# A change to a kernel

A Trainium2 kernel in raw Bass. Each change is traced through the code before it is run; then its result is given, and at the end why.

## The inputs

From the reference program:

~~~python
D_MODEL = 1024
BATCH = 1
SEQ = 256
DEPTH = 2
N_MIXERS = 3
CHUNK = 64
D_FF = 2816
LN_EPS = 1e-5
NORM_EPS = 1e-6
DN_ALPHA = (2 * DEPTH) ** 0.25
DN_BETA = (8 * DEPTH) ** -0.25
GLA_HEADS = 4
GLA_DK = D_MODEL // (2 * GLA_HEADS)
GLA_DV = D_MODEL // GLA_HEADS
GLA_KEY = GLA_HEADS * GLA_DK
GLA_VAL = GLA_HEADS * GLA_DV
GLA_RANK = 16
GLA_TAU = 16.0
GLA_SPLITS = (GLA_KEY, GLA_KEY, GLA_VAL, GLA_VAL, GLA_RANK)
RET_HEADS = 4
RET_DK = D_MODEL // RET_HEADS
RET_DV = 2 * D_MODEL // RET_HEADS
RET_KEY = RET_HEADS * RET_DK
RET_VAL = RET_HEADS * RET_DV
RET_SPLITS = (RET_KEY, RET_KEY, RET_VAL, RET_VAL)
ROPE_BASE = 10000.0
SSD_INNER = 2 * D_MODEL
SSD_HEADDIM = 64
SSD_HEADS = SSD_INNER // SSD_HEADDIM
SSD_GROUPS = 4
SSD_HPG = SSD_HEADS // SSD_GROUPS
SSD_STATE = 128
SSD_CONV = 4
SSD_CONV_DIM = SSD_INNER + 2 * SSD_GROUPS * SSD_STATE
SSD_SPLITS = (SSD_INNER, SSD_CONV_DIM, SSD_HEADS)
N_LAYERS_A = len(range(0, DEPTH, N_MIXERS))
DEPTH_2 = 1
HEAD_DIM = 64
def setup_inputs(seed=0):
    out = dict(first_inputs(seed))
    for name, value in second_inputs(seed + 1).items():
        if name != "x":
            out[name + "_2"] = value
    return out
def setup_inputs(seed=0):
    import zlib
    import numpy as np
    out = dict(_drawn_inputs(seed))
    spreads = {}
    factors = {'gla_b_gate': 5.616,
     'gla_norm_g': 8.0,
     'ret_norm_g': 24.624,
     'b_forget_2': 64.0,
     'ln1_b_2': 2.925,
     'ln2_b_2': 2.869}
    for name, (base, spread) in spreads.items():
        noise = np.random.default_rng([zlib.crc32(name.encode()), seed]).standard_normal(out[name].shape)
        drawn = base * np.exp(spread * noise) if base else spread * noise
        out[name] = __import__('jax').numpy.asarray(drawn.astype(out[name].dtype))
    for name, factor in factors.items():
        out[name] = (out[name] * factor).astype(out[name].dtype)
    return out
~~~

## The kernel

This version passes the check below. Parts that the changes do not touch are left out, as marked.

~~~python
from contextlib import ExitStack
import concourse.bass as bass
import numpy as np
from concourse import mybir
F32 = mybir.dt.float32
F32R = mybir.dt.float32r
U32 = mybir.dt.uint32
ALU = mybir.AluOpType
ACT = mybir.ActivationFunctionType
AX_X = mybir.AxisListType.X
P = 128
D = 1024
TOK = 256
TB = TOK // P
KC = D // P
NCOL = 512
TILE = 2048
POOL_COLS = 1024
RING = 3
# ... lines 20 to 22 left out
GLA_HEADS, GLA_DK, GLA_DV, GLA_RANK, GLA_TAU = 4, 128, 256, 16, 16.0
CHUNK = 64
RET_HEADS, RET_DK, RET_DV = 4, 256, 512
HEADS, HEAD_DIM = 8, 64
IDX_HEADS = 16
# ... lines 28 to 53 left out
def build(nc, io):
    ctx = ExitStack()
    with ctx:
        def sb(name, shape, dt=F32, where=ctx):
            return where.enter_context(nc.sbuf_tensor(name, shape, dt))
        def sem(name):
            return ctx.enter_context(nc.semaphore(name))
# ... lines 61 to 86 left out
        ident, tri, later_of, ones = (cst[:, i, :] for i in range(4))
        squares = sb("squares", [P, D])
        bank = ctx.enter_context(nc.psum_tensor("psum", [P, 8, NCOL], F32))
        acc = bank[:, 0:4, :]
# ... lines 91 to 99 left out
        with ExitStack() as ph:
            g_qT = sb("gla_qT", [P, GLA_HEADS, TOK], F32, ph)
            g_kT = sb("gla_kT", [P, GLA_HEADS, TOK], F32, ph)
            g_v = sb("gla_v", [P, TB, D], F32, ph)
            g_r = sb("gla_r", [P, TB, D], F32, ph)
# ... lines 105 to 116 stand in the diff
            g_wg = sb("gla_w_gate", [P, GLA_DK], F32, ph)
# ... lines 118 to 125 stand in the diff
            r_g = sb("ret_g", [P, TB, 2 * D], F32, ph)
            r_rot = sb("ret_rot", [P, 2, 2, 2, TOK], F32, ph)
            r_after = r_rot[:, :, :, :, :].rearrange("p a b c t -> p (a b c t)")
            r_s = r_after[:, 0:RET_HEADS * CAUSAL].rearrange("p (h c) -> p h c", h=RET_HEADS)
# ... lines 130 to 182 left out
        pair_free = [sem("pair_free0"), sem("pair_free1")]
# ... lines 184 to 190 left out
        var_ready, rstd_ready = sem("var_ready"), sem("rstd_ready")
# ... lines 192 to 197 left out
        half_ready, wide_copied, last_gate_summed = sem("half_ready"), sem("wide_copied"), sem("last_gate_summed")
        dve_step, pool_step, act_step = sem("dve_step"), sem("pool_step"), sem("act_step")
        out_stored = sem("out_stored")
        gla_loaded, ret_loaded, att_loaded = sem("gla_loaded"), sem("ret_loaded"), sem("att_loaded")
# ... lines 202 to 210 stand in the diff
        rs_hi, rs_split, v_split = sem("rs_hi"), sem("rs_split"), sem("v_split")
        ret_o, ret_normed = sem("ret_o"), sem("ret_normed")
        unit_copied = sem("unit_copied")
        small_ready, small_copied = sem("small_ready"), sem("small_copied")
# ... lines 215 to 227 left out
        pairs = [work[:, 0:2, :], work[:, 2:4, :]]
        quarter_pair = [pairs[0], pairs[0], pairs[1], pairs[0]]
        ret_hi = lambda c: r_hi2[:, c:c + 2, :] if c < KC else x_hi[:, c - KC:c - KC + 2, :]
        block_acc = lambda tb: acc[:, 2 * tb:2 * tb + 2, :]
# ... lines 232 to 258 left out
        def _(sp):
# ... lines 260 to 267 left out
            with sp.Fori(0, rounds) as i:
                for n in range(RING, 2 * RING):
                    src = io["weights"][bass.ds(sp.snap(i * RING + n), 1)].rearrange("a p n -> (a p) n")
                    sp.wait_ge(lo_split, i * RING + (n - RING + 1))
                    sp.dma_start(raw[:, n % RING, :], src).then_inc(weight_loaded[n % RING], 16)
# ... lines 273 to 282 left out
        def _(pool):
            step = [0]
            def link(ins):
                step[0] += 1
                ins.then_inc(pool_step, 1)
                pool.wait_ge(pool_step, step[0])
# ... lines 289 to 295 left out
            def split_lo_piece(n, ln):
                s = slot_of(n)
                pool.wait_ge(piece_hi, ln)
                nc.gpsimd.tensor_tensor(w_lo[:, s, 0:POOL_COLS], raw[:, s, 0:POOL_COLS], w_hi[:, s, 0:POOL_COLS].bitcast(F32),
                                        ALU.subtract).then_inc(piece_split, 1)
            def load_rows(ln):
                for j in range(2):
                    pool.dma_start(ln_rows[:, j, :], io["ln_rows"][2 * (ln - 1) + j:2 * (ln - 1) + j + 1, :]
                                   .to_broadcast([P, D])).then_inc(rows_loaded, 16)
# ... lines 305 to 363 left out
        def _(act):
            step = [0]
            def link(ins):
                step[0] += 1
                ins.then_inc(act_step, 1)
                act.wait_ge(act_step, step[0])
            def split_hi(n, i=0, first_piece=False):
                if n >= N_TILES:
                    return
                s = slot_of(n)
                act.wait_ge(weight_loaded[s], i * 16 + 16 * (n // RING + 1))
                if n >= RING:
                    act.wait_ge(weights_used, i * RING + (n - RING + 1))
                if first_piece:
                    nc.scalar.activation(w_hi[:, s, 0:POOL_COLS], raw[:, s, 0:POOL_COLS], ACT.Copy).then_inc(piece_hi, 1)
                whole = slice(POOL_COLS if first_piece else 0, 2 * D)
                nc.scalar.activation(w_hi[:, s, whole], raw[:, s, whole], ACT.Copy).then_inc(hi_split, 1)
# ... lines 381 to 390 left out
            def layer_norm(ln, end):
                for tb in range(TB):
                    act.wait_ge(mean_ready, 2 * (ln - 1) + tb + 1)
                    link(nc.scalar.activation(squares[:, :], xn[:, tb, :], ACT.Square, bias=scaled_mean[:, tb:tb + 1],
                                              scale=D ** -0.5, accum_out=variance[:, tb:tb + 1]))
# ... lines 396 to 407 left out
            def ffn(n0, f):
# ... lines 409 to 412 left out
                def hidden_hi(j, slot, src, i=0):
                    nc.scalar.activation(hid_hi[:, 2 * slot:2 * slot + 2, :], src, ACT.Copy).then_inc(hid_hi_done, 1)
# ... lines 415 to 428 left out
                def summed_step(j, i=0):
# ... lines 430 to 434 left out
                    for at, banks in halves_of(j):
                        nc.scalar.activation(gate_up[:, at:at + 2, :], against_lo(banks), ACT.Copy).then_inc(against_lo_copied, 1)
# ... lines 437 to 447 left out
            def against_lo_half(what, half, n, banks, out, scale=1.0):
# ... lines 449 to 452 left out
                nc.scalar.activation(out, against_lo(banks), ACT.Copy, scale=scale).then_inc(wide_copied, 1)
            def unit(n, u, out, func=ACT.Copy, scale=1.0):
                split_hi(n + 3)
                act.wait_ge(weights_used, n + 2)
                src = pairs[u % 2]
                ins = nc.scalar.activation(out, src, func, scale=scale)
                ins.then_inc(pair_free[u % 2], 1)
                split_hi(n + 4)
            def quarters_hi(n):
                for k in range(4):
                    cols = slice(k * NCOL, (k + 1) * NCOL)
                    act.wait_ge(half_loaded[n] if k < 2 else weight_loaded[n], 16)
                    nc.scalar.activation(w_hi[:, n, cols], raw[:, n, cols], ACT.Copy).then_inc(first_hi if k < 3 else hi_split, 1)
            act.dma_start(ident, io["constants"][:, 0, :]).then_inc(ident_loaded, 16)
# ... lines 467 to 470 left out
            rows_hi("x", 1, block_acc(1))
            split_hi(2)
            ffn(N_FFN0, 0)
            for dst, name in ((g_tail, "gla_w_low"), (g_wg, "gla_w_gate"), (g_bg, "gla_b_gate"),
                              (g_cst, "gla_constants")):
# ... lines 476 to 480 left out
            nc.scalar.activation(g_tail_parts[:, :, :], g_tail[:, :, :], ACT.Copy).then_inc(tail_hi_done, 1)
            unit(n, 0, g_v[:, :, 0:512])
            act.wait_ge(low_ready, 1)
            nc.scalar.activation(g_low[:, :], acc[:, 0, 0:TOK], ACT.Copy).then_inc(low_copied, 1)
            flat = lambda t: t.rearrange("p h t -> p (h t)")
            unit(n + 2, 1, g_v[:, :, 512:1024])
            act.wait_ge(naz_ready, 1)
            link(nc.scalar.activation(g_t[:, :, :], g_t[:, :, :], ACT.Exp))
# ... lines 489 to 502 stand in the diff
                    last = nc.scalar.activation(x_hi[:, 4 * b + half:4 * b + 4:2, tb * P:(tb + 1) * P],
                                                pairs[b][:, tb, :].rearrange("p (c t) -> p c t", c=4)[:, half::2, :],
                                                ACT.Copy, scale=g_gain[:, half:half + 1])
                last.then_inc(turned_hi, 1)
            def gate_copied(u):
                act.wait_ge(pair_free[u % 2], u // 2 + 1)
                act.sem_inc(unit_copied, 1)
            def square_sums(tb):
                for h in range(GLA_HEADS):
                    act.wait_ge(gla_o, 2 * tb + h // 2 + 1)
                    src = acc[:, 2 * tb + h // 2, (h % 2) * GLA_DV:(h % 2 + 1) * GLA_DV]
                    link(nc.scalar.activation(g_junk[:, :], src, ACT.Square,
                                              accum_out=g_ss[:, 4 * tb + h:4 * tb + h + 1]))
                act.sem_inc(var_ready, 1)
            act.wait_ge(weights_used, n + 10)
# ... lines 518 to 531 stand in the diff
            for j in range(2):
                split_hi(N_GLA_OUT + j + 3)
            layer_norm(2, N_FFN1)
            ffn(N_FFN1, 1)
# ... lines 536 to 550 left out
            act.dma_start(r_gain, io["ret_gain"].to_broadcast([P, RET_DV])).then_inc(ret_loaded, 16)
            for u in range(5, 8):
                unit(n, u, r_v[:, :, (u - 4) * 512:(u - 3) * 512])
                n += 2
                if u == 6:
                    act.wait_ge(rs_decayed, RET_HEADS)
                    nc.scalar.activation(s_hi, r_s, ACT.Copy).then_inc(rs_hi, 1)
            def quarter_hi(h):
                for b in range(2):
                    act.wait_ge(turned, turns["ret"] + 2 * h + b + 1)
                    nc.scalar.activation(ret_hi(4 * h + 2 * b), two(quarter_pair[h][:, b, :]), ACT.Copy).then_inc(turned_hi, 1)
            for u in range(8, 12):
# ... lines 563 to 566 left out
                nc.scalar.activation(r_g[:, :, (u - 8) * 512:(u - 7) * 512], pairs[u % 2], ACT.Silu).then_inc(pair_free[u % 2], 1)
                act.wait_ge(pair_free[u % 2], ret_count(u))
# ... lines 569 to 581 left out
            act.dma_start(a_bf[:, :], io["b_forget"].to_broadcast([P, HEADS])).then_inc(att_loaded, 16)
            layer_norm(6, N_SEC)
            n = N_SEC
            def part(u, out, scale=1.0, mid=None):
# ... lines 586 to 589 left out
                nc.scalar.activation(out, pairs[u % 2], ACT.Copy, scale=scale).then_inc(pair_free[u % 2], 1)
# ... lines 591 to 604 left out
            def copy_sums():
                act.wait_ge(cum_f, 1)
                nc.scalar.activation(a_c[:, :, :], acc[:, 1, 0:TB * HEADS].rearrange("p (t h) -> p t h", t=TB), ACT.Copy)
                nc.scalar.activation(a_cT[:, 0, :], acc[0:HEAD_DIM + HEADS, 0, 0:TOK], ACT.Copy, scale=-1.0).then_inc(cT_copied, 1)
# ... lines 609 to 615 left out
            def pt_copy(br, heads):
                for h in heads:
                    act.wait_ge(p_turned, 8 * br + h + 1)
                    nc.scalar.activation(a_pt[:, h, :], acc[:, h % 4, 0:CAUSAL], ACT.Copy).then_inc(pt_act, 1)
            def out_hi(br):
                act.wait_ge(o_ready, br + 1)
                nc.scalar.activation(as_pair(a_oh[:, 4 * br:4 * br + 4, :]), acc[:, 0:2, :], ACT.Copy).then_inc(o_hi_done, 1)
            def stick_abs(r):
                rows = slice(4 * r, 4 * r + 4)
                act.wait_ge(sb_masked, r + 1)
                link(nc.scalar.activation(a_pt[:, rows, :], a_p[:, rows, :], ACT.Abs))
            def stick_small(r):
                rows = slice(4 * r, 4 * r + 4)
                link(nc.scalar.activation(a_pt[:, rows, :], a_pt[:, rows, :], ACT.Exp, scale=-1.0))
            def stick_ln(r):
                rows = slice(4 * r, 4 * r + 4)
# ... lines 632 to 637 left out
            def stick_exp(r):
                rows = slice(4 * r, 4 * r + 4)
# ... lines 640 to 659 left out
            rows = HEAD_DIM + IDX_HEADS + HEADS
# ... lines 661 to 769 left out
        def _(dve):
# ... lines 771 to 775 left out
            def link(ins):
                dve.wait_ge(dve_step, mark(ins))
# ... lines 778 to 796 left out
            def layer_norm(ln, end, scale):
                dve.wait_ge(rows_loaded, 32 * ln)
                for tb in range(TB):
# ... lines 800 to 836 left out
                    elif ln < 8 and tb == 1:
                        dve.wait_ge(hi_split, end + 2)
# ... lines 839 to 861 left out
            def ffn(n0, f):
                j0 = f * FFN_STEPS
                def hidden(j, up, i=0):
                    dve.wait_ge(silu_done, i * 3 + j + 1)
                    nc.vector.tensor_tensor(hid[:, 0:2, :], silu_g[:, :, :], up, ALU.mult).then_inc(hid_done, 1)
                def hidden_lo(j, slot, src, i=0):
                    dve.wait_ge(hid_hi_done, i * 3 + j + 1)
                    nc.vector.tensor_tensor(hid_lo[:, 2 * slot:2 * slot + 2, :], src,
                                            hid_hi[:, 2 * slot:2 * slot + 2, :].bitcast(F32),
                                            ALU.subtract).then_inc(hid_ready, 1)
# ... lines 872 to 884 left out
                def summed_step(j, i=0):
# ... lines 886 to 889 left out
                    for part, (at, banks) in enumerate(halves_of(j)):
                        dve.wait_ge(against_lo_copied, i * 6 + 2 * summed_before(f, j) + part + 1)
                        nc.vector.tensor_tensor(gate_up[:, at:at + 2, :], against_hi(banks), gate_up[:, at:at + 2, :],
                                                ALU.add).then_inc(up_summed if at else gate_summed, 1)
# ... lines 894 to 904 left out
            def quarters_lo(n):
                for k in range(4):
                    cols = slice(k * NCOL, (k + 1) * NCOL)
                    dve.wait_ge(first_hi if k < 3 else hi_split, 3 * n + k + 1 if k < 3 else n + 1)
                    nc.vector.tensor_tensor(w_lo[:, n, cols], raw[:, n, cols], w_hi[:, n, cols].bitcast(F32),
                                            ALU.subtract).then_inc(first_lo if k < 3 else lo_split, 1)
            nc.vector.memset(squares[:, 0:P], 1.0).then_inc(warm_ready, 1)
            rows_lo("x", 0, block_acc(0), (0,))
            quarters_lo(0)
            rows_lo("x", 0, block_acc(0), (1,))
            quarters_lo(1)
            rows_lo("x", 1, block_acc(1))
# ... lines 917 to 920 left out
            def tail_lo(lo, whole, hi, count):
                dve.wait_ge(tail_hi_done, count)
                nc.vector.tensor_tensor(lo[:, :, :], whole[:, :, :], hi[:, :, :].bitcast(F32), ALU.subtract).then_inc(tail_ready, 1)
            dve.wait_ge(gla_loaded, 16 * 5)
            dve.wait_ge(tail_hi_done, 1)
            second = lambda t: t.rearrange("p c (h s r) -> p (c h) s r", s=2, r=GLA_RANK)[:, :, 1, :]
            nc.vector.tensor_tensor(second(g_tail_parts[:, :, :]), second(g_tail[:, :, :]), second(g_tail_parts[:, :, :]).bitcast(F32),
# ... lines 928 to 934 stand in the diff
                last = nc.vector.tensor_scalar(g_z[:, h, :], acc[:, h, 0:TOK], g_bg[:, h:h + 1], None, ALU.add)
            link(last)
            nc.vector.scalar_tensor_tensor(out=g_t[:, :, :], in0=g_z[:, :, :], scalar=-1.0, in1=g_z[:, :, :],
                                           op0=ALU.mult, op1=ALU.min).then_inc(naz_ready, 1)
            split_lo(n + 6)
            dve.wait_ge(ln1p_ready, 1)
# ... lines 941 to 979 stand in the diff
                head = lambda h: (slice(h * GLA_DV, (h + 1) * GLA_DV), acc[:, 2 * tb + h // 2, (h % 2) * GLA_DV:(h % 2 + 1) * GLA_DV],
                                  rstd[:, 4 * tb + h:4 * tb + h + 1])
                for h in range(2, 4):
                    cols, src, root = head(h)
                    last = nc.vector.tensor_scalar(g_v[:, tb, cols], src, root, None, ALU.mult)
                mark(last)
                dve.wait_ge(unit_copied, 1)
                for h in range(2):
                    cols, src, root = head(h)
                    last = nc.vector.scalar_tensor_tensor(out=g_v[:, tb, cols], in0=src, scalar=root, in1=g_r[:, tb, cols],
                                                          op0=ALU.mult, op1=ALU.mult)
                last.then_inc(mixed, 1)
            def gated_rest():
                dve.wait_ge(dve_step, step[0])
                dve.wait_ge(unit_copied, 2)
                for tb in range(TB):
                    cols = slice(2 * GLA_DV, 4 * GLA_DV)
                    nc.vector.tensor_tensor(g_v[:, tb, cols], g_v[:, tb, cols], g_r[:, tb, cols], ALU.mult).then_inc(mixed, 1)
            def gained_lo(tb, b):
                dve.wait_ge(turned_hi, turns["gla"] + 2 * b + tb + 1)
                for half in range(2):
                    part = lambda t: t[:, 4 * b + half:4 * b + 4:2, tb * P:(tb + 1) * P]
                    last = nc.vector.scalar_tensor_tensor(
# ... lines 1003 to 1018 stand in the diff
            for j in range(2):
                split_lo(N_GLA_OUT + j + 3)
            layer_norm(2, N_FFN1, 1.0)
# ... lines 1022 to 1025 left out
            def values_lo(u, copied):
                dve.wait_ge(pair_free[u % 2], copied)
                cols = slice(max(u - 4, 0) * NCOL, (max(u - 4, 0) + 1) * NCOL)
                nc.vector.tensor_tensor(v_lo[:, :, cols], pairs[u % 2], r_v[:, :, cols].bitcast(F32), ALU.subtract).then_inc(v_split, 1)
# ... lines 1030 to 1034 left out
            for u in range(4):
                n += 2
                for j in range(2):
                    src = r_sum[:, j]
                    sum_half(f"ret{u + 1}", j, pairs[1 - j], src).then_inc(pair_free[1 - j], 1)
                    dve.wait_ge(pair_free[1 - j], u + 4 + j)
# ... lines 1041 to 1048 left out
            for u in range(5, 8):
# ... lines 1050 to 1053 left out
                if u == 6:
                    dve.wait_ge(rs_hi, 1)
                    nc.vector.tensor_tensor(s_lo, r_s, s_hi.bitcast(F32), ALU.subtract).then_inc(rs_split, 1)
                if u == 5:
                    for h in range(RET_HEADS):
                        dve.wait_ge(rs_ready, h + 1)
                        nc.vector.tensor_tensor(r_s[:, h, :], acc[:, h, 0:CAUSAL], decay[:, h, :],
                                                ALU.mult).then_inc(rs_decayed, 1)
# ... lines 1062 to 1080 left out
            def gated_head(h):
                dve.wait_ge(gate_ready, h + 1)
                cols = slice(h * RET_DV, (h + 1) * RET_DV)
                nc.vector.tensor_tensor(r_o[:, :, cols], r_o[:, :, cols], r_g[:, :, cols], ALU.mult).then_inc(mixed, 1)
            def quarter_lo(h):
                for b in range(2):
                    c = 4 * h + 2 * b
                    dve.wait_ge(turned_hi, turns["ret"] + 2 * h + b + 1)
                    nc.vector.tensor_tensor(r_lo[:, c:c + 2, :], two(quarter_pair[h][:, b, :]), ret_hi(c).bitcast(F32),
                                            ALU.subtract).then_inc(operand_ready, 1)
# ... lines 1091 to 1119 left out
            def index_scores(p):
                dve.wait_ge(relu_done, p + 1)
                tb, first = dot_passes[p]
# ... lines 1123 to 1125 left out
                for b in range(2):
                    for i in range(per):
                        h = first + 2 * i + b
                        src = relu[:, p % 2, b * NCOL + i * width:b * NCOL + (i + 1) * width]
# ... lines 1130 to 1140 left out
            def logits(br, g):
# ... lines 1142 to 1150 left out
                for h in heads:
                    b, i = h % 2, (h - heads[0]) // 2
                    src = acc[:, 2 * ((g + br) % 2) + b, i * width:(i + 1) * width]
                    last = nc.vector.tensor_tensor_reduce(
                        out=a_p[:, h, cols], in0=src, in1=a_p[:, h, cols] if br == 0 else causal[:, cols],
                        scale=1.0, scalar=-3.4e38, op0=ALU.add, op1=ALU.max, accum_out=a_max[:, 0, tb, h:h + 1])
# ... lines 1157 to 1182 left out
            def stick_beta(r):
                rows = slice(4 * r, 4 * r + 4)
# ... lines 1185 to 1187 left out
            def stick_logs(r):
                rows = slice(4 * r, 4 * r + 4)
                nc.vector.tensor_tensor(a_p[:, rows, :], a_pt[:, rows, :], a_p[:, rows, :], ALU.subtract).then_inc(sb_l, 1)
            def stick_lo(r):
                dve.wait_ge(sb_hi, r + 1)
                rows = slice(4 * r, 4 * r + 4)
                nc.vector.tensor_tensor(l_lo[:, rows, :], a_p[:, rows, :], l_hi[:, :, :].bitcast(F32), ALU.subtract).then_inc(sb_lo, 1)
            def stick_sum(r):
                dve.wait_ge(sb_later, r + 1)
                rows = slice(4 * r, 4 * r + 4)
# ... lines 1198 to 1368 left out
        def _(pe):
            mm = nc.tensor.matmul
# ... lines 1371 to 1388 left out
            def first_unit(n, out, what, turn_second, blocks=range(TB)):
                for tb in blocks:
                    t = slice(tb * P, (tb + 1) * P)
                    for s in range(2):
                        slot = slot_of(n + s)
                        chunks = [(4 * s + k, slice(k * NCOL, (k + 1) * NCOL)) for k in range(4)]
                        def hi_by_hi():
                            pe.wait_ge(hi_split, n + s + 1)
                            pe.wait_ge(turned_hi, turns[what] + 2 * tb + s + 1)
                            for c, cols in chunks:
                                mm(out[:, tb, :], x_hi[:, c, t], w_hi[:, slot, cols], start=c == 0, stop=False,
                                   skip_group_check=True)
# ... lines 1401 to 1425 left out
            def tokens_unit(n, out, i=0, between={}):
                for s in range(2):
                    slot = slot_of(n + s)
                    pe.wait_ge(lo_split, i + (n + s + 1))
                    for k in range(4):
                        c = 4 * s + k
                        if c in between:
                            between[c]()
                        cols = slice(k * NCOL, (k + 1) * NCOL)
                        for tb in range(TB):
                            t = slice(tb * P, (tb + 1) * P)
                            last = three(out[:, tb, :], x_hi[:, c, t], x_lo[:, c, t], w_hi[:, slot, cols], w_lo[:, slot, cols],
                                         c == 0, c == KC - 1)
                    last.then_inc(weights_used, 1)
# ... lines 1440 to 1550 left out
            def turn_hidden(j, cols, banks):
                pe.wait_ge(hid_done, j + 1)
                src = hid[:, :, :].rearrange("p c t -> p (c t)")
# ... lines 1554 to 1592 left out
            def opening_unit(out, turn_first, turn_second):
                def by_hi(n, k, operand, start):
                    mm(out[:, 0, :], operand[:, 4 * n + k, 0:P], w_hi[:, n, k * NCOL:(k + 1) * NCOL], start=start, stop=False,
                       skip_group_check=True)
# ... lines 1597 to 1627 left out
            turn_x1 = turn_rows("x", xn, 1, block_acc(1), x_loaded[1], lambda b: 16)
            opening_unit(pairs[0], turn_rows("x", xn, 0, block_acc(0), x_loaded[0], lambda b: 16), turn_x1)
# ... lines 1630 to 1634 left out
            for c in range(KC):
                for part in (x_hi, x_lo):
                    last = mm(acc[:, 0, 0:TOK], g_tail_parts[:, c, :], part[:, c, :], start=c == 0 and part is x_hi,
                              stop=c == KC - 1 and part is x_lo, skip_group_check=True)
            last.then_inc(low_ready, 1)
            def gate_logits():
                pe.wait_ge(low_copied, 1)
                for h in range(GLA_HEADS):
# ... lines 1643 to 1715 stand in the diff
            ffn(N_FFN1, 1)
            normed_unit(N_FFN2, pairs[0], 3)
            ffn(N_FFN2, 2)
            n = N_RET
            normed_unit(n, pairs[0], 4)
            def head_scores():
                pe.wait_ge(rope_done, 8)
                for h in range(RET_HEADS):
                    for kb, cols in ((0, slice(0, TOK)), (1, slice(TOK, CAUSAL))):
                        for c in range(2):
                            last = mm(acc[:, h, cols], r_qk[:, 1, 2 * h + c, kb * P:(kb + 1) * P],
# ... lines 1727 to 1750 left out
            def first_quarter():
                pe.wait_ge(pair_free[0], ret_count(10))
                turn_quarter(0)
            between = {8: {4: lambda: head_outputs(0)}, 11: {4: first_quarter}}
            for u in range(1, RET_UNITS):
                if u < 5:
                    features_halves(n + 2 * u, (pairs[1], pairs[0]), (lambda: u > 1 and pe.wait_ge(pair_free[1], u + 2),
                                                                      lambda: (pe.wait_ge(pair_free[0], u + 3),
                                                                               u == 1 and pe.wait_ge(v_split, 1))), f"ret{u}")
                    continue
                pe.wait_ge(pair_free[u % 2], ret_count(u) - 1)
# ... lines 1762 to 1777 left out
            pe.wait_ge(pair_free[1], ret_count(11))
# ... lines 1779 to 1789 left out
            def await_pair(u):
                pe.wait_ge(pair_free[u % 2], pair_count(u) - 1)
# ... lines 1792 to 1800 left out
            def turn_small():
                pe.wait_ge(small_copied, 1)
                rows = slice(HEAD_DIM, HEAD_DIM + IDX_HEADS + HEADS)
# ... lines 1804 to 1806 left out
            def dots(p):
                if p >= 2:
                    pe.wait_ge(relu_done, p - 1)
                tb, first = dot_passes[p]
# ... lines 1811 to 1813 left out
                for i in range(NCOL // width):
                    for b in range(2):
                        h = first + 2 * i + b
                        rows = slice(HEAD_DIM * b, HEAD_DIM * (b + 1))
# ... lines 1818 to 1831 left out
            def key_sums(g):
                tb, heads = groups[g]
                width = TOK if tb else P
                for i in range(len(heads) // 2):
                    for part in range(2):
                        for b in range(2):
                            rows = slice(HEAD_DIM * b, HEAD_DIM * b + HEADS)
# ... lines 1839 to 1842 left out
            def logits(br, g):
                tb, heads = groups[g]
                width = TOK if tb else P
                for h in heads:
                    b, i = h % 2, (h - heads[0]) // 2
                    rows = slice(HEAD_DIM * b, HEAD_DIM * (b + 1))
# ... lines 1849 to 1860 left out
            def values(br, pt):
                for h in range(HEADS):
                    rows = slice(HEAD_DIM * (h % 2), HEAD_DIM * (h % 2 + 1))
# ... lines 1864 to 1867 left out
                    last = mm(out[:, P:TOK], a_v[:, br, 1, cols], pt[:, h, TOK:CAUSAL], start=False, stop=True,
                              skip_group_check=True)
# ... lines 1870 to 1874 left out
            def stick_logits(r):
                for i in range(4):
                    h = 4 * r + i
                    rows = slice(HEAD_DIM * (h % 2), HEAD_DIM * (h % 2 + 1))
# ... lines 1879 to 2007 left out
def _weight_stream(a):
# ... lines 2009 to 2039 left out
    small = np.concatenate(small + [np.zeros((D, P - HEAD_DIM - IDX_HEADS - HEADS), np.float32)], 1)
    return np.stack(tiles), small
def _row_groups(w):
    groups = np.zeros((P, GLA_DK), np.float32)
    for h in range(GLA_HEADS):
        for part in range(2):
            at = 32 * h + part * GLA_RANK
            groups[at:at + GLA_RANK] = w[:, h * GLA_DK:(h + 1) * GLA_DK]
    return groups
def _constants():
    f = np.float32
# ... lines 2051 to 2059 stand in the diff
    decays = []
    for h in range(RET_HEADS):
        gap = t[None, :] - t[:, None]
        d = np.where(gap >= 0, np.exp(np.maximum(gap, 0) * log_g[h]), 0.0) * RET_DK ** -0.5
        decays += [d[0:P, :], d[P:, P:]]
    ret = np.concatenate([np.cos(angle), np.sin(angle)] + decays, 1).astype(f)
    gap = np.concatenate([i[:, None] - i[None, :], P + i[:, None] - t[None, :]], 1)
    before = np.where(np.concatenate([i[:, None] < t[None, :], i[:, None] < i[None, :]], 1), 0.0, NEG)
    att = np.stack([np.where(gap >= 0, 0.0, NEG), -gap, before], 1).astype(f)
    return square, gla, ret, att
def kernel(**inputs):
    import concourse.bacc as _bacc
    from concourse.bass_utils import run_bass_kernel_spmd as _run
    a = {k: np.asarray(v) for k, v in inputs.items()}
    weights, small = _weight_stream(a)
    square, gla, ret, att = _constants()
# ... lines 2076 to 2096 left out
    for name, v in arrays.items():
        data[f"in_{name}"] = np.ascontiguousarray(v)
        io[name] = nc.dram_tensor(f"in_{name}", v.shape, F32, kind="ExternalInput").ap()
    io["out"] = nc.dram_tensor("out_0", (TB, P, D), F32, kind="ExternalOutput").ap()
# ... lines 2101 to 2103 left out
~~~

## The check

Each version is built for the chip and then run in the instruction-level simulator with its race detector on. The run must end, and the outputs must be finite and agree with the reference within bounds. A version can fail by a data race, a semaphore race, a deadlock, NaN or inf, wrong values, a read of memory that it has not written, or a refusal by the build. The simulator fills memory that was never written with NaN and refuses most reads of bytes that still belong to an earlier tile.

## Change 1, to the kernel above

~~~diff
--- before.py
+++ after.py
@@ -105,12 +105,11 @@
             g_z = sb("gla_z", [P, GLA_HEADS, TOK], F32, ph)
             g_t = sb("gla_t", [P, GLA_HEADS, TOK], F32, ph)
             g_cum = sb("gla_cum", [P, GLA_HEADS, TOK], F32, ph)
-            g_up = sb("gla_exp_cum", [P, GLA_HEADS, TOK], F32, ph)
-            g_dn = sb("gla_exp_minus_cum", [P, GLA_HEADS, TOK], F32, ph)
-            g_end = sb("gla_exp_to_end", [P, GLA_HEADS, TOK], F32, ph)
-            g_kend = sb("gla_k_end", [P, TB, GLA_HEADS * GLA_DK], F32, ph)
-            g_s = sb("gla_scores", [P, TB, GLA_HEADS, P], F32, ph)
-            g_state = sb("gla_state", [P, 3, GLA_HEADS, GLA_DV], F32, ph)
+            g_up = sb("gla_exp_mid", [P, GLA_HEADS, TOK], F32, ph)
+            g_dn = sb("gla_exp_minus_mid", [P, GLA_HEADS, TOK], F32, ph)
+            g_far = sb("gla_across", [P, GLA_HEADS, TOK], F32, ph)
+            g_mid = sb("gla_from_middle", [P, GLA_HEADS, TOK], F32, ph)
+            g_s = sb("gla_scores", [P, TB + 1, GLA_HEADS, P], F32, ph)
             g_tail = sb("gla_w_low", [P, KC, P], F32, ph)
             g_tail_parts = sb("gla_w_low_parts", [P, KC, P], F32R, ph)
             g_low = sb("gla_low", [P, TOK], F32, ph)
@@ -118,8 +117,9 @@
             g_gain = sb("gla_gain", [P, 2], F32, ph)
             g_cst = sb("gla_constants", [P, TOK + GLA_HEADS * P], F32, ph)
             g_junk = sb("gla_junk", [P, GLA_DV], F32, ph)
-            chunk_keep = g_cst[:, 0:TOK]
-            chunk_mask = g_cst[:, TOK:TOK + GLA_HEADS * P]
+            block_keep = g_cst[:, 0:TOK]
+            causal_mask = g_cst[:, TOK:TOK + GLA_HEADS * P]
+            k_far, q_far = g_far[:, :, 0:P], g_far[:, :, P:TOK]
         with ExitStack() as ph:
             r_qk = sb("ret_qkT", [P, 2, KC, TOK], F32, ph)
             r_v = sb("ret_v", [P, TB, 2 * D], F32R, ph)
@@ -202,9 +202,9 @@
         low_ready, low_copied, z_ready = sem("low_ready"), sem("low_copied"), sem("z_ready")
         naz_ready, ln1p_ready, cum_ready = sem("naz_ready"), sem("ln1p_ready"), sem("cum_ready")
         exp_ready, dec_ready = sem("exp_ready"), sem("dec_ready")
-        kend_turned, kend_copied = sem("kend_turned"), sem("kend_copied")
+        far_copied = sem("far_copied")
         gs_ready, gs_masked = sem("gs_ready"), sem("gs_masked")
-        upd_ready, state_ready, gla_o = sem("upd_ready"), sem("state_ready"), sem("gla_o")
+        gla_o = sem("gla_o")
         ss_ready, gate_ready, mixed = sem("ss_ready"), sem("gate_ready"), sem("mixed")
         rot_ready, rope_done = sem("rot_ready"), sem("rope_done")
         rs_ready, rs_decayed = sem("rs_ready"), sem("rs_decayed")
@@ -489,14 +489,14 @@
             nc.scalar.activation(g_t[:, :, :], g_t[:, :, :], ACT.Ln, bias=1.0).then_inc(ln1p_ready, 1)
             unit(n + 4, 2, as_pair(g_qT[:, :, :]), scale=GLA_DK ** -0.5)
             act.wait_ge(cum_ready, 1)
-            nc.scalar.activation(g_up[:, :, :], g_cum[:, :, :], ACT.Exp, scale=1.0 / GLA_TAU)
-            nc.scalar.activation(g_dn[:, :, :], g_cum[:, :, :], ACT.Exp, scale=-1.0 / GLA_TAU)
-            nc.scalar.activation(g_end[:, :, :], g_end[:, :, :], ACT.Exp, scale=1.0 / GLA_TAU).then_inc(exp_ready, 1)
+            nc.scalar.activation(k_far, k_far, ACT.Exp, scale=1.0 / GLA_TAU)
+            nc.scalar.activation(q_far, g_cum[:, :, P:TOK], ACT.Exp, scale=1.0 / GLA_TAU)
+            nc.scalar.activation(g_up[:, :, :], g_mid[:, :, :], ACT.Exp, scale=1.0 / GLA_TAU)
+            nc.scalar.activation(g_dn[:, :, :], g_mid[:, :, :], ACT.Exp, scale=-1.0 / GLA_TAU).then_inc(exp_ready, 1)
             unit(n + 6, 3, as_pair(g_kT[:, :, :]))
             split_hi(n + 11)
-            for tb in range(TB):
-                act.wait_ge(kend_turned, tb + 1)
-                nc.scalar.activation(g_kend[:, tb, :], acc[:, 3 * tb, :], ACT.Copy).then_inc(kend_copied, 1)
+            act.wait_ge(gs_ready, TB + 1)
+            nc.scalar.activation(g_s[:, TB].rearrange("p h i -> p (h i)"), acc[:, 0, :], ACT.Copy).then_inc(far_copied, 1)
             def gained_hi(tb, b):
                 act.wait_ge(turned, turns["gla"] + 2 * b + tb + 1)
                 for half in range(2):
@@ -518,14 +518,14 @@
             nc.scalar.activation(g_r[:, :, 0:512], pairs[0], ACT.Silu).then_inc(pair_free[0], 1)
             gate_copied(4)
             split_hi(n + 12)
-            split_hi(n + 13)
             square_sums(0)
             square_sums(1)
+            split_hi(n + 13)
             gained_hi(0, 0)
+            gained_hi(1, 0)
             act.wait_ge(weights_used, n + 12)
             nc.scalar.activation(g_r[:, :, 512:1024], pairs[1], ACT.Silu).then_inc(pair_free[1], 1)
             gate_copied(5)
-            gained_hi(1, 0)
             split_hi(n + 14)
             for tb in range(TB):
                 gained_hi(tb, 1)
@@ -928,7 +928,7 @@
                                     ALU.subtract).then_inc(tail_ready, 1)
             split_lo(n + 3)
             split_lo(n + 4)
-            link(nc.vector.memset(g_s[:, :, :, :], 0.0))
+            link(nc.vector.memset(g_s[:, 0:TB, :, :], 0.0))
             split_lo(n + 5)
             dve.wait_ge(z_ready, 1)
             for h in range(GLA_HEADS):
@@ -941,39 +941,28 @@
             link(nc.vector.scalar_tensor_tensor(out=g_z[:, :, :], in0=g_z[:, :, :], scalar=0.0, in1=g_t[:, :, :],
                                                 op0=ALU.min, op1=ALU.subtract))
             for h in range(GLA_HEADS):
-                last = nc.vector.tensor_tensor_scan(g_cum[:, h, :], chunk_keep, g_z[:, h, :], 0.0, ALU.mult, ALU.add)
+                last = nc.vector.tensor_tensor_scan(g_cum[:, h, :], block_keep, g_z[:, h, :], 0.0, ALU.mult, ALU.add)
             link(last)
-            cum_c = g_cum[:, :, :].rearrange("p h (c t) -> p (h c) t", t=CHUNK)
-            nc.vector.tensor_tensor(g_end[:, :, :].rearrange("p h (c t) -> p (h c) t", t=CHUNK),
-                                    cum_c[:, :, CHUNK - 1:CHUNK].to_broadcast([P, 16, CHUNK]), cum_c,
+            cum_b = g_cum[:, :, :].rearrange("p h (b t) -> p (h b) t", t=P)
+            nc.vector.tensor_tensor(k_far, g_cum[:, :, P - 1:P].to_broadcast([P, GLA_HEADS, P]), g_cum[:, :, 0:P], ALU.subtract)
+            nc.vector.tensor_tensor(g_mid[:, :, :].rearrange("p h (b t) -> p (h b) t", t=P), cum_b,
+                                    cum_b[:, :, CHUNK - 1:CHUNK].to_broadcast([P, TB * GLA_HEADS, P]),
                                     ALU.subtract).then_inc(cum_ready, 1)
             for j in range(7, 10):
                 split_lo(n + j)
             dve.wait_ge(exp_ready, 1)
             for pair in pair_free:
                 dve.wait_ge(pair, 2)
-            nc.vector.tensor_tensor(g_qT[:, :, :], g_qT[:, :, :], g_up[:, :, :], ALU.mult)
-            nc.vector.tensor_tensor(g_end[:, :, :], g_kT[:, :, :], g_end[:, :, :], ALU.mult)
+            nc.vector.tensor_tensor(k_far, g_kT[:, :, 0:P], k_far, ALU.mult)
+            nc.vector.tensor_tensor(q_far, g_qT[:, :, P:TOK], q_far, ALU.mult)
+            nc.vector.tensor_tensor(g_up[:, :, :], g_qT[:, :, :], g_up[:, :, :], ALU.mult)
             nc.vector.tensor_tensor(g_dn[:, :, :], g_kT[:, :, :], g_dn[:, :, :], ALU.mult).then_inc(dec_ready, 1)
             split_lo(n + 10)
             split_lo(n + 11)
             for tb in range(TB):
                 dve.wait_ge(gs_ready, tb + 1)
-                nc.vector.copy_predicated(g_s[:, tb].rearrange("p h i -> p (h i)"), chunk_mask.bitcast(U32),
+                nc.vector.copy_predicated(g_s[:, tb].rearrange("p h i -> p (h i)"), causal_mask.bitcast(U32),
                                           acc[:, 1 + tb, :]).then_inc(gs_masked, 1)
-            def state(c):
-                dve.wait_ge(upd_ready, c + 1)
-                src = (block_acc(1), block_acc(0), pairs[0])[c].rearrange("p a (b v) -> p (a b) v", b=2)
-                if c == 0:
-                    nc.vector.tensor_copy(g_state[:, 0], src).then_inc(state_ready, 1)
-                    return
-                dve.wait_ge(state_ready, c)
-                for h in range(GLA_HEADS):
-                    end = c * CHUNK + CHUNK - 1
-                    last = nc.vector.scalar_tensor_tensor(out=g_state[:, c, h, :], in0=g_state[:, c - 1, h, :],
-                                                          scalar=g_up[:, h, end:end + 1], in1=src[:, h, :],
-                                                          op0=ALU.mult, op1=ALU.add)
-                last.then_inc(state_ready, 1)
             def gated_output(tb):
                 count[0] += 1
                 dve.wait_ge(rstd_ready, count[0])
@@ -1003,16 +992,13 @@
                         out=part(x_lo), in0=pairs[b][:, tb, :].rearrange("p (c t) -> p c t", c=4)[:, half::2, :],
                         scalar=g_gain[:, half:half + 1], in1=part(x_hi).bitcast(F32), op0=ALU.mult, op1=ALU.subtract)
                 last.then_inc(operand_ready, 1)
-            state(0)
-            state(1)
             split_lo(n + 12)
+            for tb in range(TB):
+                gated_output(tb)
             split_lo(n + 13)
-            state(2)
-            gated_output(0)
-            gained_lo(0, 0)
-            gated_output(1)
+            for tb in range(TB):
+                gained_lo(tb, 0)
             gated_rest()
-            gained_lo(1, 0)
             split_lo(n + 14)
             for tb in range(TB):
                 gained_lo(tb, 1)
@@ -1643,73 +1629,48 @@
                     rows = slice(32 * h, 32 * h + 2 * GLA_RANK)
                     last = mm(acc[:, h, 0:TOK], g_wg[rows, :], g_low[rows, :], start=True, stop=True, skip_group_check=True)
                 last.then_inc(z_ready, 1)
-            def chunk_scores():
+            def block_scores():
                 pe.wait_ge(dec_ready, 1)
-                for tb in range(TB):
-                    for h in range(GLA_HEADS):
-                        last = nc.tensor.transpose(acc[:, 3 * tb, h * P:(h + 1) * P], g_end[:, h, tb * P:(tb + 1) * P], ident)
-                    last.then_inc(kend_turned, 1)
                 for tb in range(TB):
                     t = slice(tb * P, (tb + 1) * P)
                     for h in range(GLA_HEADS):
-                        last = mm(acc[:, 1 + tb, h * P:(h + 1) * P], g_dn[:, h, t], g_qT[:, h, t],
+                        last = mm(acc[:, 1 + tb, h * P:(h + 1) * P], g_dn[:, h, t], g_up[:, h, t],
                                   start=(h == 0), stop=True, skip_group_check=True)
                     last.then_inc(gs_ready, 1)
-            def update(*chunks):
                 for h in range(GLA_HEADS):
-                    for c, out in chunks:
-                        rows, tb = slice((c % 2) * CHUNK, (c % 2 + 1) * CHUNK), c // 2
-                        last = mm(out[:, h // 2, (h % 2) * GLA_DV:(h % 2 + 1) * GLA_DV],
-                                  g_kend[rows, tb, h * GLA_DK:(h + 1) * GLA_DK], g_v[rows, tb, h * GLA_DV:(h + 1) * GLA_DV],
-                                  start=(h % 2 == 0), stop=True, skip_group_check=True)
-                        if h == GLA_HEADS - 1:
-                            last.then_inc(upd_ready, 1)
-            def gla_out(tb, h):
-                return acc[:, 2 * tb + h // 2, (h % 2) * GLA_DV:(h % 2 + 1) * GLA_DV]
-            def within_chunks(tb):
-                for h in range(GLA_HEADS):
-                    mm(gla_out(tb, h), g_s[:, tb, h, :], g_v[:, tb, h * GLA_DV:(h + 1) * GLA_DV],
-                       start=(h % 2 == 0), stop=False, skip_group_check=True)
-            def from_state(*chunks):
-                for h in range(GLA_HEADS):
-                    for c in chunks:
-                        rows, tb = slice((c % 2) * CHUNK, (c % 2 + 1) * CHUNK), c // 2
-                        last = mm(gla_out(tb, h)[rows], g_qT[:, h, c * CHUNK:(c + 1) * CHUNK], g_state[:, c - 1, h, :],
-                                  start=False, stop=True, skip_group_check=True)
-                        if c % 2 and h % 2:
+                    last = mm(acc[:, 0, h * P:(h + 1) * P], k_far[:, h, :], q_far[:, h, :],
+                              start=(h == 0), stop=True, skip_group_check=True)
+                last.then_inc(gs_ready, 1)
+            def block_outputs():
+                pe.wait_ge(gs_masked, TB)
+                pe.wait_ge(far_copied, 1)
+                for tb in range(TB):
+                    for h in range(GLA_HEADS):
+                        out = acc[:, 2 * tb + h // 2, (h % 2) * GLA_DV:(h % 2 + 1) * GLA_DV]
+                        cols = slice(h * GLA_DV, (h + 1) * GLA_DV)
+                        last = mm(out, g_s[:, tb, h, :], g_v[:, tb, cols], start=(h % 2 == 0), stop=tb == 0, skip_group_check=True)
+                        if tb:
+                            last = mm(out, g_s[:, TB, h, :], g_v[:, 0, cols], start=False, stop=True, skip_group_check=True)
+                        if h % 2:
                             last.then_inc(gla_o, 1)
-            def first_three_chunks():
-                pe.wait_ge(state_ready, 2)
-                for tb in range(TB):
-                    within_chunks(tb)
-                from_state(1, 2)
-                pe.wait_ge(pair_free[0], 3)
-                update((2, pairs[0]))
             def turn_gated(tb, half):
                 pe.wait_ge(mixed, 2 * half + tb + 1)
                 for j in range(4):
                     c = 4 * half + j
                     ins = nc.tensor.transpose(pairs[half][:, tb, j * P:(j + 1) * P], g_v[:, tb, c * P:(c + 1) * P], ident)
                 ins.then_inc(turned, 1)
-            def last_chunk():
-                pe.wait_ge(state_ready, 3)
-                from_state(3)
-                turn_gated(0, 0)
-            def turn_second_half():
-                pe.wait_ge(pair_free[1], 3)
+            def turn_half(half):
+                pe.wait_ge(pair_free[half], 3)
                 for tb in range(TB):
-                    turn_gated(tb, 1)
+                    turn_gated(tb, half)
             tokens_unit(n + 2, pairs[1], between={4: gate_logits})
-            for u, between in ((2, {}), (3, {}), (4, {4: chunk_scores})):
+            for u, between in ((2, {}), (3, {}), (4, {4: block_scores})):
                 pe.wait_ge(pair_free[u % 2], u // 2)
                 (features_unit if u < 4 else tokens_unit)(n + 2 * u, pairs[u % 2], between=between)
-            pe.wait_ge(kend_copied, TB)
-            pe.wait_ge(gs_masked, TB)
-            update((0, block_acc(1)), (1, block_acc(0)))
             pe.wait_ge(pair_free[1], 2)
-            tokens_unit(n + 10, pairs[1], between={4: first_three_chunks, 6: last_chunk})
+            tokens_unit(n + 10, pairs[1], between={0: block_outputs, 6: lambda: turn_half(0)})
             block_product(N_GLA_OUT, operand_ready, lambda tb, s: turns["gla"] + tb + 1, [(x_hi, x_lo, c) for c in range(4)],
-                         first=True, hooks={(0, 1, 0, 0): lambda: turn_gated(1, 0), (0, 1, 1, 0): turn_second_half})
+                         first=True, hooks={(0, 1, 1, 0): lambda: turn_half(1)})
             block_product(N_GLA_OUT + 2, operand_ready, lambda tb, s: turns["gla"] + 2 + tb + 1,
                          [(x_hi, x_lo, c) for c in range(4, 8)], final=2)
             normed_unit(N_FFN1, pairs[0], 2)
@@ -2051,9 +2012,8 @@
     i = np.arange(P)
     square = np.stack([np.eye(P), i[:, None] <= i[None, :], i[:, None] > i[None, :], np.ones((P, P))], 1).astype(f)
     t = np.arange(TOK)
-    keep = np.broadcast_to(t % CHUNK != 0, (P, TOK))
-    same = (i[:, None] // CHUNK == i[None, :] // CHUNK) & (i[:, None] <= i[None, :])
-    gla = np.concatenate([keep] + [same] * GLA_HEADS, 1).astype(f)
+    keep = np.broadcast_to(t % P != 0, (P, TOK))
+    gla = np.concatenate([keep] + [i[:, None] <= i[None, :]] * GLA_HEADS, 1).astype(f)
     inv = (np.float32(10000.0) ** (-np.arange(0, RET_DK, 2, dtype=f) / f(RET_DK))).astype(f)
     angle = (t.astype(f)[None, :] * inv[:, None]).astype(np.float64)
     log_g = np.log(1.0 - 2.0 ** (-5.0 - np.arange(RET_HEADS)))
~~~

### Trace

**Step 1. Hunks in order.**
- Buffers: `g_end`, `g_kend`, `g_state` go. `g_far` and `g_mid` arrive, `g_s` grows to `[P, 3, 4, 128]`.
- Views: `block_keep`, `causal_mask`, `k_far`, `q_far`.
- Semaphores: `kend_turned`, `kend_copied`, `upd_ready`, `state_ready` go; `far_copied` arrives.
- ACT: four Exps before `exp_ready`; one copy of bank 0 into `g_s[:, TB]`; `split_hi(n + 13)` and `gained_hi(1, 0)` move.
- DVE: memset narrowed to `0:TB`; scan over 128-token blocks; new `k_far`, `g_mid`; four products; `state` removed; `gated_output(0)` and `gated_output(1)` now run back to back.
- PE: `block_scores` (banks 0, 1, 2), `block_outputs` (banks 0 to 3), `turn_half`; hooks at c=0 and c=6 of the tile n+10 unit.
- Constants: keep is `t % P != 0`, mask is j <= i.

**Step 2. Space and shapes.** Removed per partition: 4 + 4 + 12 KiB. Added: 4 + 4 + 2 KiB. The phase shrinks by 10 KiB. `cum_b` is `[P, 8, 128]` and its broadcast is `[P, TB * GLA_HEADS, P]`, also 8 by 128. `k_far` and its broadcast are both `[P, 4, 128]`. All operands start at partition 0, so the Vector engine's different-quadrant hazard does not arise.

**Step 3. Is the arithmetic the same function?** Within a block, `g_up` holds q·exp(mid_i/16) and `g_dn` holds k·exp(-mid_j/16); their product carries exp((cum_i - cum_j)/16). Across, `k_far` carries exp((cum_127 - cum_j)/16) and `q_far` carries exp(cum_i/16), with cum restarted at t=128. That is the full decay from block 0 to block 1. The scores lie with j on partitions, so `mm(out, g_s[:, tb, h, :], g_v...)` sums over j. The causal mask keeps j <= i. Each exponent spans at most 64 steps from the middle. A masked product can span about twice that; the gate's size is in lines not printed, so overflow there is neither shown nor excluded.

**Step 4. First writers.** `k_far` and `g_mid` are written by DVE before `cum_ready`; the increment sits on the later of the two in a strict FIFO. ACT waits `cum_ready` 1 and then fills `q_far`, `g_up`, `g_dn`. DVE waits `exp_ready` 1 and both `pair_free` at 2: units 0 and 2 give pair 0 its two, units 1 and 3 give pair 1 its two, so `g_qT` and `g_kT` are complete. `g_s[:, 2]` loses its memset but ACT's copy writes all 512 columns, and `far_copied` guards its reader.

**Step 5. PSUM in `block_scores`.** `gs_ready` reaches 1 (bank 1), 2 (bank 2), 3 (bank 0). DVE waits 1 and 2, ACT waits `TB + 1` = 3. Bank 0 last held gate logits, which DVE read before `dec_ready`; that wait closes it. ACT on bank 0 and DVE on banks 1 and 2 never share a bank.

**Step 6. PSUM in `block_outputs`.** The waits `gs_masked` 2 and `far_copied` 1 free banks 0, 1 and 2; bank 3's logits were read before `dec_ready`. For tb=0, h=0 starts bank 0, h=1 finds clear bits and overwrites, and `gla_o` becomes 1; h=2, h=3 do bank 1 and `gla_o` becomes 2. For tb=1, each head writes and then accumulates its far product; `gla_o` becomes 3 and 4. `square_sums` asks for 1,1,2,2 and 3,3,4,4. The accumulation rule in the Trainium skill's PSUM page is met: a matmul without the starting flag overwrites where the bit is clear and adds where it is set.

**Step 7. Could it lock?** ACT's `split_hi(n + 11)` needs `weights_used` n+9, given after the first half of the tile n+8 unit, ahead of `block_scores`. PE then needs `lo_split` for n+10 and n+11, which DVE issues before the masked copies. At c=6, `turn_half(0)` needs `pair_free[0]` 3 (the Silu before `square_sums`) and `mixed` 2, from the two `gated_output` calls, whose inputs need only `gla_o` 4 from c=0. `split_lo(n + 12)` needs `split_hi(n + 12)`, issued before `square_sums`. `turn_half(1)` needs the second Silu, after `weights_used` n+12, which the finished unit provides. No cycle appears.

**Step 8. Does `g_v` survive until its last reader?** In `block_outputs`, the tb=1 trips add `mm(out, g_s[:, TB, h, :], g_v[:, 0, cols], ...)`. So block 0 of `g_v` is now read during tb=1, after `gla_o` has reached 2. The writer is `gated_output(0)`: `tensor_scalar(g_v[:, tb, cols], src, root, ...)` for h=2, 3 with tb=0, columns 512 to 1023, then h=0, 1 on columns 0 to 511. These are the same bytes.

The chain that releases the writer runs as follows. `square_sums(0)` waits `gla_o` 1, then 2, and does `act.sem_inc(var_ready, 1)`. The rstd producer, in lines left out, raises `rstd_ready`, and DVE waits `rstd_ready` at `count[0]`, raised by one per `gated_output`. The other wait, `unit_copied` 1, comes from `gate_copied(4)`, ahead of `square_sums` on ACT. Nothing in this chain observes `gla_o` 3 or 4.

**Step 9. Does anything else order it?** PE's order puts the tb=1 matmuls after the increment to 2, not before. DVE's earlier waits are `gs_masked`'s producers and `split_lo(n + 12)`, which needs `weights_used` at about n+10, the unit before `block_outputs`. `split_lo(n + 13)`, which would need n+11 and so come after `block_outputs`, stands after the `gated_output` calls. In the removed code, `within_chunks` for both blocks came before `from_state`, which raised `gla_o`, and block 0's rows were read by nothing later. That protection went with the old order. The unseen rstd producer could close the gap by waiting for both `var_ready` counts before its first increment; the separate increment per `square_sums` and separate count per `gated_output` point to one per block.

**Step 10. Remaining moves.** `gained_hi(0, 0)` and `gained_hi(1, 0)` overwrite `x_hi` chunks 0 to 3 after `turned`, which follows the matmuls on those chunks in PE order, and the skill's TensorE page states matmuls complete in program order. `gained_lo` waits `turned_hi`. These are closed.

**Step 11. Weighing.** The one open fault is the write-after-read on `g_v[:, 0, :]`: PE's far matmuls of tb=1 against DVE's `gated_output(0)`. In practice ACT and the rstd work take time, so the values may come out right, but no semaphore orders the two and a race detector should report it. The masked overflow is a lesser possibility. The forecast is a data race.

Verdict before the run: it fails with a data race (chance of passing: 22 in 100).

### Result

The version failed with a data race.

~~~text
RaceCondition: Single-core race (core 0)
WRITE(gla_v) without proper synchronization with prior op READ(gla_v) which is PE instruction #1395, but this WRITE is only synchronized with PE instructions through #1389.
Prior Instruction I-5166 :  PE Matmult out=[dt.float32@psum_set+1536:[[4096, 128], [1, 256]]] in=[dt.float32@gla_v_set+512:[[2048, 128], [1, 256]], dt.float32@gla_scores_set+1280:[[1536, 128], [1, 128]]] start_tensor_calc=False stop_tensor_calc=True tile_size=(128, 128) tile_position=(0, 0) 
Current Instruction I-2242 : DVE TensorScalarPtr wait:S[rstd_ready]>=3 out=[dt.float32@gla_v_set+512:[[2048, 128], [1, 256]]] in=[dt.float32@psum_set+512:[[4096, 128], [1, 256]], dt.float32@rstd_set+2:[[8, 128], [1, 1]]] op0=AluOpType.mult reverse0=False op1=AluOpType.bypass reverse1=False apply_transpose=False is_tensor_scalar_addr=False is_scalar_tensor_tensor=False is_tensor_tensor_scan=False negate_second_output=False 
~~~

## Trying a fix

Steps 8 and 9 found it. PE #1395 is the far matmul of tb=1, h=2, reading block 0 of `gla_v`; the DVE write, released by `rstd_ready` 3, is ordered only through #1389. `gated_output(0)` must also wait for `gla_o` 4, which covers every head's far read.

~~~diff
--- before.py
+++ after.py
@@ -994,4 +994,5 @@
                 last.then_inc(operand_ready, 1)
             split_lo(n + 12)
+            dve.wait_ge(gla_o, 2 * TB)
             for tb in range(TB):
                 gated_output(tb)
~~~

The fourth `gla_o` increment sits on the last far matmul, so all reads of block 0 precede both writes. `block_outputs` needs only `gs_masked`, `far_copied` and earlier splits, all issued ahead of the new wait, so no cycle forms; `mixed` is first needed at c=6. Hidden risks are another race that the first report masked, perhaps in reused phase memory, and overflow of masked scores. Both look less likely than a pass. Chance of passing: 86 in 100.

The patched version passed the check.

The pass confirms that the wait on `gla_o` closes the reported race and that no second fault stood behind it in the simulator; the patched version was not run on a chip. The patch cures the fault. It gives up the overlap of `gated_output(0)` with the tb=1 matmuls, part of which has to go as long as `gated_output(0)` overwrites `g_v` in place and the matmuls keep this order. Issuing the tb=1 matmuls ahead of those of tb=0 was not tried.

## Why change 1 failed

The deciding rule is in the Trainium skill's architecture page: engines run independently, and unsynchronised access to the same memory is a real hazard. Before the change, block 0 of `g_v` had its last reads as V in `within_chunks(0)`, ahead of every `gla_o` increment, so the wait through `rstd_ready` was enough. A chip could overwrite V before the far matmul reads it; this was not run.

The trace in hindsight. The forecast was right, and steps 8 and 9 decided it.

Step 9 inferred how the left-out rstd producer behaves; the message settles that, since a write released by `rstd_ready` is shown ordered only through a matmul ahead of the far read. Step 11's remark that the values may come out right was not tested. The overflow doubt of step 3 is settled for these inputs in the simulator, because the patched version keeps the same exponentials. The pass likewise bears out steps 5 to 7 there, with `gated_output` still placed before `split_lo(n + 13)`.

To carry over. When a restructured accumulation adds a later read of a buffer that another engine overwrites in place, follow that writer's wait back to the exact increment and check that it comes from the new last reader of the old values, or from work ordered after that reader, not merely from the first block's finished output.
